# A change to a kernel

A Trainium2 kernel in Tile for eight cores. Each change is traced through the code before it is run; then its result is given, and at the end why.

## The inputs

From the reference program:

~~~python
D_MODEL = 2048
BATCH = 1
SEQ = 256
DEPTH = 2
HEAD_DIM = 128
N_A = DEPTH // 2
N_B = DEPTH - N_A
N_HEADS_A = 12
N_KV_A = 2
HPG_A = N_HEADS_A // N_KV_A
CMP_LEN = 32
CMP_STRIDE = 16
CMP_HIDDEN = 256
SLC_BLK = 64
N_SEL = 16
WIN_A = 512
Q_BLK_A = 64
DIL_CONFIGS = ((128, 1), (512, 4), (2048, 16))
N_DIL_GROUPS = len(DIL_CONFIGS)
DIL_HEADS = 4
N_KV_B = DIL_HEADS
Q_BLK_B = 128
N_MEM = 256
N_MEM_HEADS = 4
D_FF = -(-(8 * D_MODEL) // (3 * 256)) * 256
ROPE_THETA = 10000.0
EPS = 1e-6
NEG_INF = -1e30
TINY = 1e-30
A_Q = N_HEADS_A * HEAD_DIM
A_KV = 6 * N_KV_A * HEAD_DIM
A_GATE = 3 * N_HEADS_A
MEM_Q = N_MEM_HEADS * HEAD_DIM
A_IN = A_Q + A_KV + A_GATE + MEM_Q
A_OUT_IN = A_Q + MEM_Q
B_Q = N_DIL_GROUPS * DIL_HEADS * HEAD_DIM
B_IN = B_Q + MEM_Q
B_OUT_IN = DIL_HEADS * HEAD_DIM + MEM_Q
kernel_name = "yoco_nsa_dilated_mem_swiglu"
~~~

The reference program's inputs, by name, type and shape, before any split over the cores:

~~~text
x: bfloat16 [1, 256, 2048]
mem: bfloat16 [1, 256, 2048]
a_norm_attn: bfloat16 [1, 2048]
a_w_in: bfloat16 [1, 2048, 3620]
a_gate_bias: bfloat16 [1, 36]
a_cmp_pe_k: bfloat16 [1, 32, 128]
a_cmp_w1_k: bfloat16 [1, 4096, 256]
a_cmp_w2_k: bfloat16 [1, 256, 128]
a_cmp_pe_v: bfloat16 [1, 32, 128]
a_cmp_w1_v: bfloat16 [1, 4096, 256]
a_cmp_w2_v: bfloat16 [1, 256, 128]
a_norm_mem: bfloat16 [1, 2048]
a_w_mem_kv: bfloat16 [1, 2048, 1024]
a_w_out: bfloat16 [1, 2048, 2048]
a_norm_ffn: bfloat16 [1, 2048]
a_w_gate: bfloat16 [1, 2048, 5632]
a_w_up: bfloat16 [1, 2048, 5632]
a_w_down: bfloat16 [1, 5632, 2048]
kv_norm: bfloat16 [2048]
w_kv_shared: bfloat16 [2048, 1024]
b_norm_attn: bfloat16 [1, 2048]
b_w_in: bfloat16 [1, 2048, 2048]
b_norm_mem: bfloat16 [1, 2048]
b_w_mem_kv: bfloat16 [1, 2048, 1024]
b_w_out: bfloat16 [1, 1024, 2048]
b_norm_ffn: bfloat16 [1, 2048]
b_w_gate: bfloat16 [1, 2048, 5632]
b_w_up: bfloat16 [1, 2048, 5632]
b_w_down: bfloat16 [1, 5632, 2048]
final_norm: bfloat16 [2048]
~~~

## The kernel

This version passes the check below. Parts that the changes do not touch are left out, as marked.

~~~python
import numpy as np
import ml_dtypes
import concourse.bass as bass
from concourse import mybir
S8 = ("core_a", "core_b", "hbm")
BF = mybir.dt.bfloat16
H = mybir.dt.float16
HS = 1.0 / 16
F32 = mybir.dt.float32
ACT = mybir.ActivationFunctionType
OP = mybir.AluOpType
X = mybir.AxisListType.X
G8 = [list(range(8))]
D = 2048
KT = 16
T = 128
FF = 704
# ... lines 18 to 45 left out
def _consts():
# ... lines 47 to 51 left out
    for c in range(8):
        for h in range(2):
# ... lines 54 to 64 left out
            for g, (w, r) in enumerate(((128, 1), (512, 4), (2048, 16))):
# ... lines 66 to 71 left out
    for c in range(8):
        f = [c < 6, c not in (2, 3), c < 4]
        for i, v in enumerate(f):
# ... lines 75 to 82 left out
def kernel(tc, ins, outs):
    nc = tc.nc
    out = outs[0]
    V, A, P, PE = nc.vector, nc.scalar, nc.gpsimd, nc.tensor
# ... lines 87 to 94 left out
    with tc.sbuf_pool(name="sb", bufs=1) as sb, tc.sbuf_pool(name="wk", bufs=2) as wk, \
            tc.psum_pool(name="ps", bufs=1) as ps, tc.manual_schedule():
# ... lines 97 to 103 left out
        def ldw(o, i):
            depth = depths[0]
            d = nc.sync.dma_start(out=o, in_=i)
            if len(chain) >= depth:
                tc.add_manual_dep(d.ins, chain[-depth].ins.name, SY, reason="paced load")
            chain.append(d)
            return d
        def bank(name, dt=F32):
            return ps.tile([128, 512 if dt == F32 else 1024], dt, name=name, tag="b", bufs=8)
        early2 = sb.tile([128, 2 * KT * FF], BF, name="early2", tag="wgu")
        xin = [early2[:, D * h:D * h + D] for h in range(2)]
        ident = sb.tile([128, 128], BF, name="ident")
        gsrc0 = sb.tile([16, 128], BF, name="gsrc0")
        gsrc = sb.tile([86, 128], BF, name="gsrc")
# ... lines 118 to 126 left out
        lds(ident[:], id_d[:, :])
# ... lines 128 to 130 left out
        wkt = sb.tile([128, KT, 128], BF, name="wkt")
        ok_ = sp * 128 + ((sp + 2) // 8) * 256 + 1536
        ld(wkt[:], win[:, :, bass.ds(ok_, 128)])
        wv = sb.tile([128, KT, 64], BF, name="wv")
        ov = sp * 64 + (sp // 4) * 256 + 2304
        ld(wv[:], win[:, :, bass.ds(ov, 64)])
        pes = sb.tile([8, 128], BF, name="pes")
# ... lines 138 to 141 left out
        wq = sb.tile([128, KT, 256], BF, name="wq")
# ... lines 143 to 147 left out
        memin = [early[:, 8192 + 2048 * h:10240 + 2048 * h].bitcast(BF) for h in range(2)]
        for h in range(2):
            ldw(memin[h], ins["mem"][0, 128 * h:128 * h + 128, :])
        for i in range(3, 5):
            ld_gain(i)
        xo = wk.tile([128, 2, 256], BF, name="xo", tag="qc")
        w1 = sb.tile([128, 2, 4, 256], BF, name="w1")
        w2 = sb.tile([128, 2, 2, 128], BF, name="w2")
        for i, n in enumerate("kv"):
            ldw(w1[:, i], ins[f"a_cmp_w1_{n}"][0].rearrange("(l p) c -> p l c", p=128))
        wg = sb.tile([128, KT, 36], BF, name="wg")
        ldw(wg[:], win[:, :, 3072:3108])
        ld(xo[:], ins["x"][0, :, bass.ds(sp * 256, 256)].rearrange("(t p) c -> p t c", p=128))
        ld_gain(5)
        wmem = [sb.tile([128, KT, 128], BF, name="wmema", tag="wmem"), sb.tile([128, KT, 128], BF, name="wmemb", tag="wkt")]
        def load_wmem(l):
            src = ins["ab"[l] + "_w_mem_kv"][0].rearrange("(k p) c -> p k c", p=128)
            for k in range(0, KT, 4):
                ldw(wmem[l][:, k:k + 4], src[:, k:k + 4])
                if l == 0 and k == 4:
                    ld_gain(6)
                    ld_gain(7)
        def load_wout(l):
            kt = 16 if l == "a" else 8
            t = sb.tile([128, kt, 256], BF, name=f"wout{l}", tag="wq")
            src = ins[f"{l}_w_out"][0].rearrange("(k p) c -> p k c", p=128)
# ... lines 174 to 188 stand in the diff
            for k in range(5):
                for j in range(2):
                    ldw(wdt[:, k, 1024 * j:1024 * j + 1024], ds_[128 * k:128 * k + 128, 1024 * j:1024 * j + 1024])
            ldw(wdt[0:64, 5, :], ds_[640:704, :])
            return wdt
        load_wmem(0)
        gb = sb.tile([1, 36], BF, name="gb")
        ld(gb[:], ins["a_gate_bias"][:, :])
        hm = sb.tile([96, 6], F32, name="hm")
        ld(hm[:], hm_d[:, :])
        masks = sb.tile([128, MEND], BF, name="masks")
# ... lines 200 to 209 stand in the diff
        V.tensor_copy(identh[:], ident[:])
        ones_r = sb.tile([1, 128], BF, name="ones_r")
        V.memset(ones_r[:], 1.0)
        ones_c = sb.tile([128, 1], BF, name="ones_c")
        V.memset(ones_c[:], 1.0)
        mhalf = sb.tile([128, 1], F32, name="mhalf")
        V.memset(mhalf[:], -0.5)
        onesf = sb.tile([128, 128], F32, name="onesf")
        V.memset(onesf[:], 1.0)
        exp6 = sb.tile([32, 2, 96], F32, name="exp6")
        for h in range(2):
            V.tensor_copy(exp6[:, h].rearrange("p (a b) -> p a b", a=6), ident[0:32, 16 * h:16 * h + 16].unsqueeze(1).to_broadcast([32, 6, 16]))
        ones8 = onesf[0:8, :]
        def warm(n):
            p = bank("warm")
            for _ in range(n):
                PE.matmul(p[:, 0:512], lhsT=ident[:], rhs=ident[:].unsqueeze(1).to_broadcast([128, 4, 128]), start=True, stop=True)
# ... lines 227 to 231 left out
        def g_at_rows():
            tp = bank("tpg", BF)
            PE.transpose(tp[:, 0:16], gsrc0[:], ident[0:16, 0:16])
            V.tensor_copy(g_at[:], tp[:, 0:16])
        gains = sb.tile([128, 86], F32, name="gains")
        def gain_rows():
            tp = bank("tpg", BF)
            PE.transpose(tp[:, 0:86], gsrc[:], ident[0:86, 0:86])
            V.tensor_copy(gains[:], tp[:, 0:86])
        _, g_mem, g_kv, g_b, g_memb = (gains[:, 16 * i:16 * i + 16] for i in range(5))
        g_ffa, g_ffb, g_fin = (gains[:, 80 + 2 * i:82 + 2 * i] for i in range(3))
        def rope_base(i, h):
            t = wk.tile([128, 2, 128], F32, name="rt", tag="rt", bufs=4)
            tok = slice(128 * h, 128 * h + 128)
            P.tensor_scalar(out=t[:, 0], in0=cs[:, 0, tok], scalar1=fl[:, 2 * i:2 * i + 1], scalar2=fl[:, 2 * i + 1:2 * i + 2],
                            op0=OP.mult, op1=OP.add)
            P.tensor_scalar(out=t[:, 1], in0=cs[:, 1, tok], scalar1=fl[:, 2 * i:2 * i + 1], scalar2=None, op0=OP.mult)
            return t
        def rope_scale(t, rb):
            V.tensor_tensor(out=t[:], in0=t[:], in1=rb.unsqueeze(1).to_broadcast([128, 2, 128]), op=OP.mult)
        def bcast_col(col, dst):
            dgf = wk.tile([128, 128], F32, name="dgf", tag="rb", bufs=1)
            V.tensor_scalar(out=dgf[:], in0=ident[:], scalar1=col, scalar2=None, op0=OP.mult)
            p = bank("rbp")
            PE.matmul(p[:, 0:128], lhsT=onesf[:], rhs=dgf[:], start=True, stop=True)
            V.tensor_copy(dst, p[:, 0:128])
# ... lines 258 to 265 left out
        hT = [sb.tile([128, 2, T], F32, name=f"hT{h}") for h in range(2)]
        rxb, rxc, xb, rta = {}, {}, {}, {}
        def prep_x(h):
            tok = slice(128 * h, 128 * h + 128)
            ss = wk.tile([128, 4], F32, name="ssx")
            if h == 0:
                V.scalar_tensor_tensor(out=sqj.rearrange("p (k t) -> p k t", k=KT), in0=xin[h].rearrange("p (k t) -> p k t", k=KT), scalar=1.0,
                                       in1=xin[h].rearrange("p (k t) -> p k t", k=KT), op0=OP.mult, op1=OP.mult, accum_out=ss[:, 0:1])
            banks = []
            for j in range(2):
                tpx = bank("tpx", BF).rearrange("p (k t) -> p k t", k=8)
                for k in range(8):
                    PE.transpose(tpx[:, k], xin[h][:, 128 * (8 * j + k):128 * (8 * j + k) + 128], ident[:])
# ... lines 279 to 281 left out
            for k in range(KT):
                A.activation(out=xT[:, k, tok], in_=banks[k // 8][:, k % 8], func=ACT.Copy, scale=g_at[:, k:k + 1])
            xb[h] = (banks, ss)
        def prep_sq(h):
            A.activation(out=sqj.rearrange("p (k t) -> p k t", k=KT), in_=xin[h].rearrange("p (k t) -> p k t", k=KT), func=ACT.Square, accum_out=xb[h][1][:, 0:1])
        def prep_lo(h, k0, k1):
            tok = slice(128 * h, 128 * h + 128)
            for k in range(k0, k1):
                V.scalar_tensor_tensor(out=xlo[:, k, tok], in0=xb[h][0][k // 8][:, k % 8], scalar=g_at[:, k:k + 1], in1=xT[:, k, tok], op0=OP.mult, op1=OP.subtract)
        def prep_r1(h):
            ss = xb[h][1]
            rc_ = sb.tile([128, 1], F32, name=f"rxc{h}")
            V.tensor_scalar(out=ss[:, 1:2], in0=ss[:, 0:1], scalar1=1.0 / D, scalar2=EPS, op0=OP.mult, op1=OP.add)
            P.tensor_tensor(out=rc_[:], in0=ss[:, 1:2], in1=mhalf[:], op=OP.pow)
            rxc[h] = rc_
        def prep_r2(h):
            rb_ = wk.tile([128, 128], F32, name=f"rxb{h}", tag=f"r{h}", bufs=1)
# ... lines 299 to 302 left out
        def blend(pst, n, dst):
            tb = wk.tile([128, 256], H, name="blt", tag="blt", bufs=1)
            A.activation(out=tb[:, 0:n * 128], in_=pst, func=ACT.Copy)
            tq = bank("tpb", H)
            for i in range(n):
                PE.transpose(tq[:, 128 * i:128 * i + 128], tb[:, 128 * i:128 * i + 128], identh[:])
            V.tensor_scalar(out=dst, in0=tq[:, 0:n * 128], scalar1=fl[:, 5:6], scalar2=None, op0=OP.mult)
            V.scalar_tensor_tensor(out=dst, in0=tb[:, 0:n * 128], scalar=fl[:, 4:5], in1=dst, op0=OP.mult, op1=OP.add)
        def fold(t, g, dve=KT):
            for k in range(KT):
                if k < dve:
                    A.activation(out=t[:, k].bitcast(H), in_=t[:, k], func=ACT.Copy, scale=g[:, k:k + 1])
                else:
                    V.tensor_scalar(out=t[:, k].bitcast(H), in0=t[:, k], scalar1=g[:, k:k + 1], scalar2=None, op0=OP.mult)
                yield
        mshs = {}
        def mem_norm_a(h):
            tok = slice(128 * h, 128 * h + 128)
            src = memin[h]
            ss = wk.tile([128, 2], F32, name="ss")
            A.activation(out=sqj.rearrange("p (k t) -> p k t", k=KT), in_=src.rearrange("p (k t) -> p k t", k=KT), func=ACT.Square, accum_out=ss[:, 0:1])
            mshs[h] = ss
        def mem_norm_r(h):
            ss = mshs[h]
            V.tensor_scalar(out=ss[:, 1:2], in0=ss[:, 0:1], scalar1=1.0 / D, scalar2=EPS, op0=OP.mult, op1=OP.add)
            P.tensor_tensor(out=ss[:, 1:2], in0=ss[:, 1:2], in1=mhalf[:], op=OP.pow)
# ... lines 329 to 331 left out
        def mem_norm_c(h):
            tok = slice(128 * h, 128 * h + 128)
            sh = memin[h].bitcast(H)
            for j in range(2):
                tpx = bank("tph", H).rearrange("p (k t) -> p k t", k=8)
                for k in range(8):
                    PE.transpose(tpx[:, k], sh[:, 128 * (8 * j + k):128 * (8 * j + k) + 128], identh[:])
                A.activation(out=mT(h, j), in_=tpx, func=ACT.Copy)
        def mem_mm(l):
            p = bank("mkv")
# ... lines 342 to 345 left out
        def mem_kv(l, dst):
            blend(mem_mm(l)[:, 0:256], 2, dst)
        def rope(pst, n, tab):
            a = wk.tile([128, 2, 128], F32, name="ra", tag="ra")
            b = wk.tile([128, 2, 128], F32, name="rb", tag="rb", bufs=1)
            p3 = pst.rearrange("p (i t) -> p i t", i=n)
            co, si = (tab[:, j].unsqueeze(1).to_broadcast([128, n, 128]) for j in range(2))
            V.tensor_tensor(out=b[0:64, 0:n], in0=p3[64:128], in1=si[64:128], op=OP.mult)
            V.tensor_tensor(out=b[64:128, 0:n], in0=p3[0:64], in1=si[0:64], op=OP.mult)
            V.tensor_tensor(out=a[:, 0:n], in0=p3, in1=co, op=OP.mult)
            return a, b
        def bcast(cc, sem, o, i, **kw):
            inc = cc.remote_dma_broadcast_einops(o, i, remote_sem=sem, **kw)
            cc.wait_inc(sem, inc, acquire=[o])
        class Stat:
            def __init__(self, ssall, name):
                self.ss, self.name = ssall, name
            def a(self):
                p = bank("str")
                PE.matmul(p[:, 0:1], lhsT=self.ss, rhs=ones8[:, 0:1], start=True, stop=True)
# ... lines 366 to 377 stand in the diff
        def send_h(cc, sems, h, gain, dst, ssdst):
            hsrc = hT[h]
            hb = wk.tile([128, 2, T], H, name="hb", tag="hb", bufs=1)
            sqt = wk.tile([128, 2, T], BF, name="sqt", tag="sqt", bufs=1)
            if gain is None:
                V.tensor_scalar(out=hb[:], in0=hsrc[:], scalar1=HS, scalar2=None, op0=OP.mult)
            else:
                for f in range(2):
# ... lines 386 to 397 stand in the diff
                for k in range(nh):
# ... lines 399 to 465 stand in the diff
                                kk = 128 if k < 5 else 64
                                PE.matmul(p[:, 128 * i:128 * i + 128], lhsT=wdt[0:kk, k, c0:c0 + 128], rhs=act[0:kk, k],
                                          start=(k == 0 and i == 0), stop=(k == 5 and i == 3))
                    o = part[:, 4 * s4:4 * s4 + 4].rearrange("p a t -> p (a t)")
                    if s4 == 0:
                        A.activation(out=o, in_=p[:], func=ACT.Copy)
                    else:
                        V.tensor_copy(o, p[:])
                        bcast(cc, sems[f], dn[f], part[:], rearrange="R p S t -> S p R t")
                    yield
        def dn_fin(dn, h):
            p = bank("df")
            for f in range(2):
                for rr in range(8):
                    PE.matmul(p[:, 128 * f:128 * f + 128], lhsT=identh[:], rhs=dn[f][:, rr], start=(rr == 0), stop=(rr == 7))
            V.scalar_tensor_tensor(out=hT[h][:], in0=p[:, 0:256].rearrange("p (f t) -> p f t", f=2), scalar=1.0 / HS, in1=hT[h][:], op0=OP.mult, op1=OP.add)
        def mem_attn(qpads, kvm, osend, nh0):
            sc = bank("scm")
            for m in range(4):
                for i, qp in enumerate(qpads):
                    PE.matmul(sc[32 * m:32 * m + 32, 0:256], lhsT=qp[:, m], rhs=kvm[:, m, :], start=(i == 0), stop=(i == len(qpads) - 1))
            yield
            st = wk.tile([128, 4], F32, name="stm", tag="stm")
            V.reduce_max(out=st[:, 0:1], in_=sc[:, 0:256], axis=X)
            V.tensor_scalar(out=st[:, 1:2], in0=st[:, 0:1], scalar1=-SCALE, scalar2=None, op0=OP.mult)
            pm = wk.tile([128, 256], H, name="pmm", tag="pmm")
            A.activation(out=pm[:], in_=sc[:, 0:256], func=ACT.Exp, scale=SCALE, bias=st[:, 1:2], accum_out=st[:, 2:3])
            yield
# ... lines 494 to 496 left out
            pt = bank("ptm")
            for kt in range(2):
                PE.matmul(pt[:, 128 * kt:128 * kt + 128], lhsT=pm[:, 128 * kt:128 * kt + 128], rhs=dg[:], start=True, stop=True)
            yield
            pts = wk.tile([128, 2, 128], H, name="ptsm", tag="ptsm")
            A.activation(out=pts[:].rearrange("p a b -> p (a b)"), in_=pt[:, 0:256], func=ACT.Copy)
            po = bank("pom")
# ... lines 504 to 507 left out
            yield
            V.tensor_copy(osend[:, nh0:nh0 + 4, :].rearrange("p a b -> p (a b)"), po[:, 0:64])
        ba = {}
        for h in range(2):
            ba["q", h] = xtile("a", "q", h, [128, 8, 4, 16])
            ba["kv", h] = xtile("a", "kv", h, [128, 8, 2, 128])
            ba["v", h] = xtile("a", "v", h, [128, 8, 64])
            ba["o", h] = xtile("a", "o", h, [128, 8, 16, 16])
            ba["hg", h] = xtile("a", "hg", h, [128, 8, 2, T])
            ba["ss", h] = xtile("a", "ss", h, [8, T], F32)
            ba["hid", h] = xtile("a", "hid", h, [128, 8, 64])
        for f in range(2):
            ba["dn", 0, f] = xtile("a", f"dn{f}", 0, [128, 8, T])
        ba["h2", 0] = xtile("a", "h2", 0, [128, 8, 2, T])
        ba["ss2", 0] = xtile("a", "ss2", 0, [8, T], F32)
        ba["mem"] = sb.tile([128, 8, 256], H, name="mem_alla", tag="mem_all")
        def run(g):
            for _ in g:
                pass
# ... lines 527 to 530 left out
        with tc.collective(replica_groups=G8, shared_outs=[t[:] for t in ba.values()], sems=19) as cc:
            sem = iter(cc.sems)
# ... lines 533 to 538 left out
            warm(6)
            pkv = {}
            def kv_mm(h):
                tok = slice(128 * h, 128 * h + 128)
                p = bank("kvp")
                for i, xx in enumerate((xT, xlo)):
# ... lines 545 to 549 left out
            def kv_ev(h):
# ... lines 551 to 554 left out
                V.tensor_tensor(out=a[:, 0], in0=a[:, 0], in1=b[:, 0], op=OP.add)
                A.activation(out=kvs[:, 0], in_=a[:, 0], func=ACT.Copy)
                A.activation(out=vs[:], in_=p[:, 128:192], func=ACT.Copy, scale=rxc[h][:])
                yield
                V.tensor_tensor(out=kvs[:, 1], in0=a[:, 0], in1=kvs[:, 0], op=OP.subtract)
                bcast(cc, next(sem), ba["kv", h][:], kvs[:], repeat="R p w f -> S p R w f")
                bcast(cc, next(sem), ba["v", h][:], vs[:], repeat="R p f -> S p R f")
            pqa = {}
            def q_mm(h, heads=(0, 1)):
                tok = slice(128 * h, 128 * h + 128)
                if 0 in heads:
                    pqa[h] = bank("qp")
                p = pqa[h]
                for i in heads:
                    for j, xx in enumerate((xT, xlo)):
                        for k in range(KT):
                            PE.matmul(p[:, 128 * i:128 * i + 128], lhsT=wq[:, k, 128 * i:128 * i + 128], rhs=xx[:, k, tok], start=(k == 0 and j == 0), stop=(k == KT - 1 and j == 1))
            def q_ev(h):
# ... lines 573 to 575 left out
                V.tensor_tensor(out=a[:], in0=a[:], in1=b[:], op=OP.add)
                a4 = a[:].rearrange("p i (s t) -> p i s t", s=8)
                qv = qs[:].rearrange("p s w i t -> p w i s t")
                A.activation(out=qv[:, 0], in_=a4, func=ACT.Copy)
                yield
                V.tensor_tensor(out=qv[:, 1], in0=a4, in1=qv[:, 0], op=OP.subtract)
                bcast(cc, next(sem), ba["q", h][:], qs[:].rearrange("p s w i t -> p s (w i) t"), rearrange="R p S i t -> S p R i t")
            def gate_mm():
                xq = wk.tile([128, KT, 32], H, name="xq", tag="xq", bufs=1)
                for h in range(2):
                    V.tensor_tensor(out=xq[:, :, 16 * h:16 * h + 16], in0=xT[:, :, bass.ds(vp * 16 + 128 * h, 16)],
                                    in1=rxb[h][:, bass.ds(vp * 16, 16)].unsqueeze(1).to_broadcast([128, KT, 16]), op=OP.mult)
                p = bank("gps")
                for k in range(KT):
                    PE.matmul(p[0:32, 0:36], lhsT=xq[:, k], rhs=wg[:, k], start=(k == 0), stop=False)
                PE.matmul(p[0:32, 0:36], lhsT=ones_r[0:1, 0:32], rhs=gb[:], start=False, stop=True)
                g16 = wk.tile([32, 36], F32, name="g16", tag="g16", bufs=1)
                V.tensor_copy(g16[:], p[0:32, 0:36])
                return g16
            def gate_ev(g16):
                p = bank("gps2")
# ... lines 597 to 605 left out
            def comp_hid(h):
# ... lines 607 to 626 left out
                bcast(cc, next(sem), ba["hid", h][:], hs[:], repeat="R p f -> S p R f")
            def attn_a(h):
# ... lines 629 to 659 left out
                th = wk.tile([128, 64], F32, name="thc", tag="thc", bufs=1)
# ... lines 661 to 684 left out
                V.reduce_max(out=mx[:, :, 0], in_=sc2[0:96, 0:32].rearrange("p (g b) -> p g b", g=2)[:, :, 0:nblk], axis=X)
                V.tensor_scalar(out=ng, in0=st[:, 0:6], scalar1=-1e20, scalar2=-SCALE, op0=OP.max, op1=OP.mult)
                prs = []
                prt = wk.tile([96, 2, 2, 256], H, name="pr", tag="prt")
                pc = wk.tile([96, 2, 16], H, name="pc", tag="pc")
                for g in range(2):
                    pr = prt[:, g]
                    for br in range(2):
                        A.activation(out=pr[:, br, 0:n], in_=scs[g][0:96, br * n:br * n + n], func=ACT.Exp, scale=SCALE, bias=ng[:, 3 * g + 1 + br:3 * g + 2 + br], accum_out=den[:, 3 * g + 1 + br:3 * g + 2 + br])
                    A.activation(out=pc[:, g, 0:nblk], in_=sc2[0:96, 16 * g:16 * g + nblk], func=ACT.Exp, scale=SCALE, bias=ng[:, 3 * g:3 * g + 1], accum_out=den[:, 3 * g:3 * g + 1])
                    prs.append(pr)
                yield
# ... lines 697 to 701 left out
                pt2 = bank("ptc")
                for g in range(2):
                    dg = wk.tile([96, 3, 96], H, name="dg", tag="dg")
                    V.tensor_tensor(out=dg[:], in0=identh[0:96, 0:96].unsqueeze(1).to_broadcast([96, 3, 96]),
                                    in1=sca[:, 3 * g:3 * g + 3].unsqueeze(2).to_broadcast([96, 3, 96]), op=OP.mult)
                    pt = bank("pta")
# ... lines 708 to 713 left out
                    A.activation(out=pq[:, 0:2 * nk].rearrange("p a b -> p (a b)"), in_=pt[:, 0:192 * nk], func=ACT.Copy)
                    pts.append(pq)
                yield
                pcs = wk.tile([16, 192], H, name="pcs", tag="pcs", bufs=1)
                V.tensor_copy(pcs[0:nblk], pt2[0:nblk, 0:192])
                po = bank("poa")
                for g in range(2):
                    og = po[:, 96 * g:96 * g + 96]
                    for br in range(2):
                        for kt in range(nk):
                            i = br * nk + kt
                            r0 = 2 * g + 4 * br
                            PE.matmul(og, lhsT=ba["v", kt][:, r0:r0 + 2].rearrange("p r f -> p (r f)"), rhs=pts[g][:, i], start=(i == 0), stop=False)
                    PE.matmul(og, lhsT=vc[0:nblk, 128 * g:128 * g + 128], rhs=pcs[0:nblk, 96 * g:96 * g + 96], start=False, stop=True)
                yield
                V.tensor_copy(os_[:, 0:12, :].rearrange("p a b -> p (a b)"), po[:, 0:192])
            osa = [sb.tile([128, 16, 16], H, name=f"osend{h}") for h in range(2)]
            def attn_a_mem(h):
                yield from mem_attn([qpad[h][:, 0], qpad[h][:, 1]], ba["mem"], osa[h], 12)
            def steps(g, n):
                for _ in range(n):
                    next(g)
            def weave(main, side, every):
                for i, _ in enumerate(main):
# ... lines 738 to 745 left out
            run(e)
# ... lines 747 to 755 left out
            run(e)
# ... lines 757 to 762 left out
            run(e)
            gain_rows()
            tp = bank("tpp", BF)
            PE.transpose(tp[:, 0:8], pes[:], ident[0:8, 0:8])
# ... lines 767 to 770 left out
            steps(fm, 4)
# ... lines 772 to 775 left out
            warm(8)
            steps(fm, 3)
# ... lines 778 to 780 left out
            run(e)
            mem_norm_c(1)
            steps(fm, 9)
# ... lines 784 to 789 left out
            bcast(cc, next(sem), ba["mem"][:], mss[0][:], repeat="R p f -> S p R f")
# ... lines 791 to 798 left out
            for h in range(2):
                tpx = bank("tpx", BF).rearrange("p (k t) -> p k t", k=8)
                for f in range(2):
                    PE.transpose(tpx[:, f], xo[:, h, 128 * f:128 * f + 128], ident[:])
                V.tensor_copy(hT[h][:], tpx[:, 0:2])
            run(a0)
            next(m0)
            run(m0)
            bcast(cc, next(sem), ba["o", 0][:], osa[0][:], repeat="R p n t -> S p R n t")
            next(a1)
            warm(6)
            rtb = [(rope_base(2, h), rope_base(0, h)) for h in range(2)]
            wdna = load_dn("a")
            ld(masks[:, MB0:], mk_d[bass.ds(sp, 1)].rearrange("a p f -> p (a f)")[:, MB0:])
            winb = sb.tile([128, KT, 256], BF, name="winb", tag="xT")
            for k in range(0, KT, 4):
                ldw(winb[:, k:k + 4], ins["b_w_in"][0].rearrange("(k p) c -> p k c", p=128)[:, k:k + 4])
            wkvb = sb.tile([128, KT, 128], BF, name="wkvb", tag="wkt")
            for k in range(0, KT, 4):
# ... lines 818 to 828 stand in the diff
            steps(G, 1)
            run(a1)
            next(m1)
            steps(G, 1)
            run(m1)
# ... lines 834 to 840 stand in the diff
                for f in (fm, fm, fm, fm, fq, fq):
                    next(f, None)
            run(fm)
            mem_kv(1, mss[1][:])
            woutb = load_wout("b")
            dna = [ba["dn", 0, f] for f in range(2)]
            fk = fold(wkvb, g_kv, 8)
# ... lines 848 to 862 stand in the diff
        bb["h2a"] = xtile("a", "h2", 1, [128, 8, 2, T])
        bb["ss2a"] = xtile("a", "ss2", 1, [8, T], F32)
        bb["o"] = sb.tile([128, 2, 8, 8, 16], H, name="o_allb", tag="w1")
        for h in range(2):
            bb["q", h] = xtile("b", "q", h, [128, 8, 2, 16])
            bb["kv", h] = sb.tile([128, 8, 128], H, name=f"kv_allb{h}", tag=f"dn{h}_all0")
            bb["hg", h] = sb.tile([128, 8, 2, T], H, name=f"hg_allb{h}", tag=f"o_all{h}")
            bb["ss", h] = sb.tile([8, T], F32, name=f"ss_allb{h}", tag=f"ss_all{h}")
            bb["dn", h] = sb.tile([128, 2, 8, T], H, name=f"dn_allb{h}", tag=f"kv_all{h}")
            bb["h2", h] = sb.tile([128, 8, 2, T], H, name=f"h2_allb{h}", tag=("hg_all0", "h2_all0")[h])
            bb["ss2", h] = sb.tile([8, T], F32, name=f"ss2_allb{h}", tag=("ss2_all0", "ss2_b1")[h])
        bb["mem"] = sb.tile([128, 8, 256], H, name="mem_allb", tag="mem_all")
        sB = [Stat(ba["ss2", 0][:], "rB0"), Stat(bb["ss2a"][:], "rB1")]
        h2a = [ba["h2", 0], bb["h2a"]]
        pk, pq = {}, {}
        def mm_k(h):
            hin = h2a[h]
            pk[h] = bank("kvb")
            for k in range(KT):
                PE.matmul(pk[h][:, 0:128], lhsT=wkvb[:, k].bitcast(H), rhs=hin[:, k // 2, k % 2], start=(k == 0), stop=(k == KT - 1))
        def mm_q(h):
            hin = h2a[h]
            pq[h] = bank("qb")
# ... lines 886 to 888 left out
        def ev_k(h):
            tk = rtb[h][0]
            rope_scale(tk, sB[h].r[:])
            a, b = rope(pk[h][:, 0:128], 1, tk)
            V.tensor_tensor(out=a[:, 0], in0=a[:, 0], in1=b[:, 0], op=OP.add)
            kvs = wk.tile([128, 128], H, name="kvsb", tag="kvs")
            blend(a[:, 0], 1, kvs[:])
            bcast(cc, next(sem), bb["kv", h][:], kvs[:], repeat="R p f -> S p R f")
        def ev_q(h):
            tq = rtb[h][1]
            rope_scale(tq, sB[h].r[:])
            qs = wk.tile([128, 8, 2, 16], H, name="qs", tag="qs")
            a, b = rope(pq[h][:, 0:256], 2, tq)
            V.tensor_tensor(out=qs[:].rearrange("p s i t -> p i s t"), in0=a[:].rearrange("p i (s t) -> p i s t", s=8),
                            in1=b[:].rearrange("p i (s t) -> p i s t", s=8), op=OP.add)
            bcast(cc, next(sem), bb["q", h][:], qs[:], rearrange="R p S i t -> S p R i t")
        def attn_b(h):
            qa = bb["q", h]
# ... lines 907 to 911 left out
            kvt = [bb["kv", i] for i in range(nk)]
            scs = []
            st = wk.tile([128, 16], F32, name="stb", tag="stb")
            for g in range(3):
                sc = bank("scb")
                PE.matmul(sc[:, 0:n], lhsT=ident[:], rhs=masks[:, moff + g * n:moff + g * n + n], start=True, stop=False)
# ... lines 918 to 922 left out
            ma = mem_attn([qpadb[h][:, 12:16]], bb["mem"], os_, 4)
            next(ma)
            yield
            for g in range(3):
                V.reduce_max(out=st[:, g:g + 1], in_=scs[g][:, 0:n], axis=X)
            V.reduce_max(out=st[:, 3:4], in_=st[:, 0:3], axis=X)
            V.tensor_scalar(out=st[:, 4:5], in0=st[:, 3:4], scalar1=-1e20, scalar2=-SCALE, op0=OP.max, op1=OP.mult)
            pr = wk.tile([128, 3, 256], H, name="prb", tag="prt")
            for g in range(3):
                A.activation(out=pr[:, g, 0:n], in_=scs[g][:, 0:n], func=ACT.Exp, scale=SCALE, bias=st[:, 4:5], accum_out=st[:, 5 + g:6 + g])
            next(ma)
            yield
            V.reduce_sum(out=st[:, 8:9], in_=st[:, 5:8], axis=X)
# ... lines 936 to 938 left out
            pt = bank("ptd")
            for kt in range(nk):
                for g in range(3):
                    PE.matmul(pt[:, 128 * kt:128 * kt + 128], lhsT=pr[:, g, 128 * kt:128 * kt + 128], rhs=dg[:], start=(g == 0), stop=(g == 2))
            next(ma)
            yield
            pts = wk.tile([128, 2, 128], H, name="ptsm", tag="ptsm")
            A.activation(out=pts[:].rearrange("p a b -> p (a b)")[:, 0:n], in_=pt[:, 0:n], func=ACT.Copy)
            next(ma)
            po = bank("pod")
            for hh in range(4):
                for kt in range(nk):
                    PE.matmul(po[:, 16 * hh:16 * hh + 16], lhsT=kvt[kt][:, 4 + hh, :], rhs=pts[:, kt, 32 * hh:32 * hh + 16], start=(kt == 0), stop=(kt == nk - 1))
            yield
            for _ in ma:
                pass
            V.tensor_copy(os_[:, 0:4, :].rearrange("p a b -> p (a b)"), po[:, 0:64])
            bcast(cc, next(sem), bb["o"][:, h], os_[:], repeat="R p n t -> S p R n t")
        mm_k(0)
        sB[0].a()
        next(G)
        with tc.collective(replica_groups=G8, shared_outs=[t[:] for t in bb.values()], sems=23) as cc:
            sem = iter(cc.sems)
            sB[0].b()
            mm_q(0)
# ... lines 964 to 969 stand in the diff
            b0, b1 = attn_b(0), attn_b(1)
# ... lines 971 to 978 stand in the diff
            next(b0)
            next(Dn)
            next(b0)
            next(Dn)
# ... lines 983 to 1021 stand in the diff
                p = bank("str")
                PE.matmul(p[:, 0:1], lhsT=bb["ss2", h][:], rhs=ones8[:, 0:1], start=True, stop=True)
                rc = wk.tile([128, 2], F32, name="rc", tag="rc")
                V.tensor_scalar(out=rc[:, 0:1], in0=p[:, 0:1], scalar1=HS * HS / D, scalar2=HS * HS * EPS, op0=OP.mult, op1=OP.add)
                P.tensor_tensor(out=rc[:, 1:2], in0=rc[:, 0:1], in1=mhalf[:], op=OP.pow)
                for j in range(2):
                    tpx = bank("tpf", H).rearrange("p (k t) -> p k t", k=8)
                    for k in range(8):
                        kk = 8 * j + k
                        PE.transpose(tpx[:, k], bb["h2", h][:, kk // 2, kk % 2], identh[:])
                    o = wk.tile([128, 1024], BF, name="fo", tag="part")[:]
                    i_ = tpx.rearrange("p a b -> p (a b)")
                    if j == 0:
                        A.activation(out=o, in_=i_, func=ACT.Copy, scale=rc[:, 1:2])
                    else:
                        V.tensor_scalar(out=o, in0=i_, scalar1=rc[:, 1:2], scalar2=None, op0=OP.mult)
                    nc.sync.dma_start(out=out[0, 128 * h:128 * h + 128, 1024 * j:1024 * j + 1024], in_=o)
            steps(Dn, 2)
# ... lines 1040 to 1044 stand in the diff
~~~

## The check

Each version is built for the chip and then run in the instruction-level simulator with its race detector on. The run must end, and the outputs must be finite and agree with the reference within bounds. A version can fail by a data race, a semaphore race, a deadlock, NaN or inf, wrong values, a read of memory that it has not written, or a refusal by the build. The simulator fills memory that was never written with NaN and refuses most reads of bytes that still belong to an earlier tile. Tile gives a tile its slot at its first write; tiles of one tag take their slots in the order in which the code first writes them, while other ready work may be reordered; a deadlock over slots is found when the kernel is built. The race detector takes semaphore waits and drains, with what follows from them, as order. Queue order serves between TensorE's matmuls and transposes, except in the row-tile case below; on another engine it does not order a compute instruction's write after an earlier compute instruction's read, whatever the distance. It also counts as data races, when nothing orders them, two engines on one PSUM bank and 32-partition quadrant, reads included; two matmuls from different row tiles of one tiling mode into one bank and quadrant; and two Pool instructions in which different Q7 cores both read or both write the same 16 partitions, the cores being counted from each operand's start partition. A wait on an engine's compute instruction covers its earlier compute instructions. Most reads of SBUF or PSUM bytes last written under another tensor's name are refused, padding included.

## Change 1, to the kernel above

~~~diff
--- before.py
+++ after.py
@@ -174,15 +174,26 @@
             for k in range(0, kt, 4):
                 ldw(t[:, k:k + 4], src[:, k:k + 4])
             return t
-        def new_gu(l):
-            t = sb.tile([128, 2 * KT * FF], BF, name=f"wgu{l}", tag="wgu")
-            return t[:].rearrange("p (k c) -> p k c", k=KT)
-        def load_gu(l, t, k0, k1):
+        GU = {}
+        gu_off = {"X": 0, "G0": 384, "U0": 640, "G1": 896, "U1": 1152}
+        def new_gu():
+            t = sb.tile([128, 2 * KT * FF], BF, name="wgu", tag="wgu")
+            for n, o in gu_off.items():
+                c = 384 if n == "X" else 256
+                GU[n] = t[:, KT * o:KT * (o + c)].rearrange("p (k c) -> p k c", k=KT)
+        def gu_tile(mt, k):
+            n, i = {0: ("G0", 0), 1: ("G0", 1), 2: ("G1", 0), 3: ("G1", 1), 4: ("X", 0), 5: ("X", 1), 6: ("X", 2),
+                    7: ("U0", 0), 8: ("U0", 1), 9: ("U1", 0), 10: ("U1", 1)}[mt]
+            return GU[n][:, k, 128 * i:128 * i + 128]
+        def load_gu(l, *names):
             gs = ins[f"{l}_w_gate"][0].rearrange("(k p) c -> p k c", p=128)
             us = ins[f"{l}_w_up"][0].rearrange("(k p) c -> p k c", p=128)
-            for k in range(k0, k1, 2):
-                ldw(t[:, k:k + 2, 0:FF], gs[:, k:k + 2])
-                ldw(t[:, k:k + 2, FF:2 * FF], us[:, k:k + 2])
+            for n in names:
+                parts = {"X": ((0, gs, 512, 192), (192, us, 0, 192)), "G0": ((0, gs, 0, 256),), "G1": ((0, gs, 256, 256),),
+                         "U0": ((0, us, 192, 256),), "U1": ((0, us, 448, 256),)}[n]
+                for k in range(0, KT, 4):
+                    for o, src, c, w in parts:
+                        ldw(GU[n][:, k:k + 4, o:o + w], src[:, k:k + 4, c:c + w])
         def load_dn(l):
             wdt = sb.tile([128, 6, D], BF, name=f"wdown{l}", tag="wdown")
             ds_ = ins[f"{l}_w_down"][0]
@@ -200,10 +211,10 @@
         ldw(masks[:, 0:MB0], mk_d[bass.ds(sp, 1)].rearrange("a p f -> p (a f)")[:, 0:MB0])
         for i, n in enumerate("kv"):
             ld(w2[:, i], ins[f"a_cmp_w2_{n}"][0].rearrange("(t p) c -> p t c", p=128))
-        wgua = new_gu("a")
-        load_gu("a", wgua, 0, 4)
+        new_gu()
+        load_gu("a", "X", "G0")
         wouta = load_wout("a")
-        load_gu("a", wgua, 4, KT)
+        load_gu("a", "U0", "G1", "U1")
         depths[0] = 2
         load_wmem(1)
         identh = sb.tile([128, 128], H, name="identh")
@@ -366,12 +377,12 @@
                 rc = wk.tile([128, 2], F32, name="rcs", tag="rc")
                 V.tensor_scalar(out=rc[:, 0:1], in0=p[:, 0:1], scalar1=HS * HS / D, scalar2=HS * HS * EPS, op0=OP.mult, op1=OP.add)
                 P.tensor_tensor(out=rc[:, 1:2], in0=rc[:, 0:1], in1=mhalf[:], op=OP.pow)
-                self.dgf = wk.tile([128, 128], F32, name="dgf", tag="rb", bufs=1)
-                V.tensor_scalar(out=self.dgf[:], in0=ident[:], scalar1=rc[:, 1:2], scalar2=None, op0=OP.mult)
+                self.dgf = wk.tile([128, 512], H, name="dgf", tag="xq", bufs=1)[:].bitcast(F32)[:, 0:128]
+                V.tensor_scalar(out=self.dgf, in0=ident[:], scalar1=rc[:, 1:2], scalar2=None, op0=OP.mult)
             def b(self):
                 self.r = wk.tile([128, 128], F32, name=self.name, tag="r" + self.name[-1], bufs=1)
                 p = bank("rbp")
-                PE.matmul(p[:, 0:128], lhsT=onesf[:], rhs=self.dgf[:], start=True, stop=True)
+                PE.matmul(p[:, 0:128], lhsT=onesf[:], rhs=self.dgf, start=True, stop=True)
                 V.tensor_copy(self.r[:], p[:, 0:128])
         def xtile(l, n, h, shape, dt=H):
             return sb.tile(shape, dt, name=f"{n}_all{l}{h}", tag=f"{n}_all{h}")
@@ -386,12 +397,14 @@
                     V.tensor_scalar(out=hb[:, f], in0=hsrc[:, f], scalar1=gain[:, f:f + 1], scalar2=HS, op0=OP.mult, op1=OP.mult)
             A.activation(out=sqt[:], in_=hsrc[:], func=ACT.Square)
             bcast(cc, sems[0], dst, hb[:], repeat="R p f t -> S p R f t")
-            p = bank("sts")
-            for f in range(2):
-                PE.matmul(p[0:1, 0:T], lhsT=ones_c[:], rhs=sqt[:, f], start=(f == 0), stop=(f == 1))
-            s1 = wk.tile([1, T], F32, name="s1", tag="s1", bufs=1)
-            A.activation(out=s1[:], in_=p[0:1, 0:T], func=ACT.Copy)
-            bcast(cc, sems[1], ssdst, s1[:], repeat="R p f -> S (R p) f")
+            def sums():
+                p = bank("sts")
+                for f in range(2):
+                    PE.matmul(p[0:1, 0:T], lhsT=ones_c[:], rhs=sqt[:, f], start=(f == 0), stop=(f == 1))
+                s1 = wk.tile([1, T], F32, name="s1", tag="s1", bufs=1)
+                A.activation(out=s1[:], in_=p[0:1, 0:T], func=ACT.Copy)
+                bcast(cc, sems[1], ssdst, s1[:], repeat="R p f -> S (R p) f")
+            return sums
         def out_proj(h, o, w, nh):
             p = bank("op")
             for f in range(2):
@@ -399,67 +412,92 @@
                     PE.matmul(p[:, 128 * f:128 * f + 128], lhsT=w[:, k, 128 * f:128 * f + 128], rhs=o[:, :, k, :], start=(k == 0), stop=(k == nh - 1))
             V.tensor_tensor(out=hT[h][:], in0=hT[h][:], in1=p[:, 0:256].rearrange("p (f t) -> p f t", f=2), op=OP.add)
         acts = {}
-        def gu_gen(h, w, rhs, stat):
+        def gu_gen(h, rhs, stat):
             act = wk.tile([128, 6, T], H, name="act", tag="act")
             acts[h] = act
             bk = {}
-            def slot(mt):
-                n, i = {5: "U0", 6: "U1", 7: "U2", 8: "U3", 0: "G0", 1: "G1", 2: "G2", 3: "G3", 9: "W0", 10: "W1", 4: "W2"}[mt]
+            slots = {5: "U0", 6: "U1", 7: "U2", 8: "U3", 0: "G0", 1: "G1", 2: "G2", 3: "G3", 9: "W0", 4: "W2", 10: "Z0"}
+            def mm(mt):
+                n, i = slots[mt]
                 if n not in bk:
                     bk[n] = bank("gu" + n).rearrange("p (i t) -> p i t", i=4)
-                return bk[n][:, int(i)]
+                o = bk[n][:, int(i)]
+                for k in range(KT):
+                    PE.matmul(o, lhsT=gu_tile(mt, k), rhs=rhs[:, k // 2, k % 2], start=(k == 0), stop=(k == KT - 1))
             lo, hi, al = slice(0, 64), slice(64, 128), slice(0, 128)
-            for pr, mts in enumerate(((5, 0, 6, 1, 7), (2, 8, 3, 9), (4, 10))):
-                for mt in mts:
-                    if mt == 0:
-                        stat.a()
-                    if mt == 7:
-                        stat.b()
-                    o = slot(mt)
-                    for k in range(KT):
-                        PE.matmul(o, lhsT=w[:, k, 128 * mt:128 * mt + 128], rhs=rhs[:, k // 2, k % 2], start=(k == 0), stop=(k == KT - 1))
-                    if mt != mts[-1]:
-                        yield
-                r = stat.r
+            def mulr(o, i, sl, n, dst, f32):
+                rb = stat.r[sl].unsqueeze(1).to_broadcast([sl.stop - sl.start, n, 128])
+                if f32:
+                    V.tensor_tensor(out=o[dst], in0=i, in1=rb, op=OP.mult)
+                else:
+                    V.scalar_tensor_tensor(out=o[dst], in0=i, scalar=0.5 * HS, in1=rb, op0=OP.mult, op1=OP.mult)
+            def gate(parts):
                 gr = wk.tile([128, 2, T], F32, name="gr", tag="gr", bufs=2)
-                ur = wk.tile([128, 2, T], H, name="ur", tag="ur", bufs=1)
+                for o, i, sl, n in parts:
+                    mulr(gr[:, o:o + n], i, sl, n, sl, True)
+                if len(parts) == 2:
+                    V.tensor_scalar(out=gr[hi, 1], in0=stat.r[hi], scalar1=0.0, scalar2=None, op0=OP.mult)
                 th = wk.tile([128, 2, T], F32, name="th", tag="th", bufs=1)
-                U, G, W = bk["U"], bk["G"], bk.get("W")
-                def mulr(o, i, sl, n, dst, f32):
-                    rb = r[sl].unsqueeze(1).to_broadcast([sl.stop - sl.start, n, 128])
-                    if f32:
-                        V.tensor_tensor(out=o[dst], in0=i, in1=rb, op=OP.mult)
-                    else:
-                        V.scalar_tensor_tensor(out=o[dst], in0=i, scalar=0.5 * HS, in1=rb, op0=OP.mult, op1=OP.mult)
-                if pr == 0:
-                    mulr(gr, G[:, 0:2], al, 2, al, True)
-                    A.activation(out=th[:], in_=gr[:], func=ACT.Tanh, scale=0.5)
-                    mulr(ur, U[hi, 0:2], hi, 2, lo, False)
-                    mulr(ur, U[lo, 1:3], lo, 2, hi, False)
-                elif pr == 1:
-                    mulr(gr, G[:, 2:4], al, 2, al, True)
-                    A.activation(out=th[:], in_=gr[:], func=ACT.Tanh, scale=0.5)
-                    mulr(ur, U[hi, 2:4], hi, 2, lo, False)
-                    mulr(ur[:, 0:1], U[lo, 3:4], lo, 1, hi, False)
-                    mulr(ur[:, 1:2], W[lo, 0:1], lo, 1, hi, False)
-                else:
-                    V.tensor_scalar(out=gr[hi, 1], in0=r[hi], scalar1=0.0, scalar2=None, op0=OP.mult)
-                    mulr(gr[:, 0:1], W[:, 2:3], al, 1, al, True)
-                    mulr(gr[:, 1:2], U[lo, 0:1], lo, 1, lo, True)
-                    A.activation(out=th[:], in_=gr[:], func=ACT.Tanh, scale=0.5)
-                    V.tensor_scalar(out=ur[hi, 1], in0=r[hi], scalar1=0.0, scalar2=None, op0=OP.mult)
-                    mulr(ur, W[hi, 0:2], hi, 2, lo, False)
-                    mulr(ur[:, 0:1], W[lo, 1:2], lo, 1, hi, False)
-                V.scalar_tensor_tensor(out=gr[:], in0=th[:], scalar=1.0, in1=gr[:], op0=OP.add, op1=OP.mult)
-                V.tensor_tensor(out=act[:, 2 * pr:2 * pr + 2], in0=gr[:], in1=ur[:], op=OP.mult)
-                yield
+                A.activation(out=th[:], in_=gr[:], func=ACT.Tanh, scale=0.5)
+                return gr, th
+            def silu(out, g):
+                V.scalar_tensor_tensor(out=out, in0=g[1][:], scalar=1.0, in1=g[0][:], op0=OP.add, op1=OP.mult)
+            def new_ur():
+                return wk.tile([128, 2, T], H, name="ur", tag="ur", bufs=1)
+            mm(5)
+            yield
+            stat.a()
+            mm(6)
+            yield
+            mm(4)
+            yield
+            stat.b()
+            mm(0)
+            yield
+            mm(1)
+            G, U, W = bk["G"], bk["U"], bk["W"]
+            g0 = gate([(0, G[:, 0:2], al, 2)])
+            yield
+            mm(7)
+            silu(g0[0][:], g0)
+            g2 = gate([(0, W[:, 2:3], al, 1), (1, U[lo, 0:1], lo, 1)])
+            yield
+            mm(8)
+            ur = new_ur()
+            mulr(ur, U[hi, 0:2], hi, 2, lo, False)
+            mulr(ur, U[lo, 1:3], lo, 2, hi, False)
+            V.tensor_tensor(out=act[:, 0:2], in0=g0[0][:], in1=ur[:], op=OP.mult)
+            silu(act[:, 4:6], g2)
+            yield
+            mm(2)
+            yield
+            mm(3)
+            g1 = gate([(0, G[:, 2:4], al, 2)])
+            ur = new_ur()
+            mulr(ur, U[hi, 2:4], hi, 2, lo, False)
+            mulr(ur[:, 0:1], U[lo, 3:4], lo, 1, hi, False)
+            silu(g1[0][:], g1)
+            yield
+            mm(9)
+            mulr(ur[:, 1:2], W[lo, 0:1], lo, 1, hi, False)
+            V.tensor_tensor(out=act[:, 2:4], in0=g1[0][:], in1=ur[:], op=OP.mult)
+            ur = new_ur()
+            mulr(ur[:, 0:1], W[hi, 0:1], hi, 1, lo, False)
+            yield
+            mm(10)
+            Z = bk["Z"]
+            mulr(ur[:, 0:1], Z[lo, 0:1], lo, 1, hi, False)
+            mulr(ur[:, 1:2], Z[hi, 0:1], hi, 1, lo, False)
+            V.tensor_tensor(out=act[:, 4], in0=act[:, 4], in1=ur[:, 0], op=OP.mult)
+            V.tensor_tensor(out=act[lo, 5], in0=act[lo, 5], in1=ur[lo, 1], op=OP.mult)
+            yield
         def dn_gen(cc, dn, sems, h, wdt):
             act = acts[h]
             for f in range(2):
                 part = wk.tile([128, 8, T], H, name="part", tag="part")
                 for s4 in range(2):
                     p = bank("dn")
-                    for ks in (range(5), (5,)):
+                    for ks in (range(4), (4,), (5,)):
                         for i in range(4):
                             c0 = 256 * (4 * s4 + i) + 128 * f
                             for k in ks:
@@ -818,11 +856,12 @@
                 ldw(wkvb[:, k:k + 4], ins["w_kv_shared"].rearrange("(k p) c -> p k c", p=128)[:, k:k + 4])
             next(m1)
             out_proj(0, ba["o", 0], wouta, 16)
-            send_h(cc, [next(sem), next(sem)], 0, g_ffa, ba["hg", 0][:], ba["ss", 0][:])
+            fs = send_h(cc, [next(sem), next(sem)], 0, g_ffa, ba["hg", 0][:], ba["ss", 0][:])
+            fs()
             next(a1)
             next(m1)
             sA = [Stat(ba["ss", h][:], f"rA{h}") for h in range(2)]
-            G = gu_gen(0, wgua, ba["hg", 0], sA[0])
+            G = gu_gen(0, ba["hg", 0], sA[0])
             steps(G, 1)
             next(a1)
             next(m1)
@@ -834,7 +873,9 @@
             bcast(cc, next(sem), ba["o", 1][:], osa[1][:], repeat="R p n t -> S p R n t")
             steps(G, 4)
             out_proj(1, ba["o", 1], wouta, 16)
-            send_h(cc, [next(sem), next(sem)], 1, g_ffa, ba["hg", 1][:], ba["ss", 1][:])
+            fs = send_h(cc, [next(sem), next(sem)], 1, g_ffa, ba["hg", 1][:], ba["ss", 1][:])
+            next(G)
+            fs()
             fm = fold(wmem[1], g_memb, 8)
             fq = fold(winb, g_b, 8)
             for _ in G:
@@ -848,15 +889,19 @@
             for _ in dn_gen(cc, [t[:] for t in dna], [next(sem), next(sem)], 0, wdna):
                 for f in (fq, fq, fk, fk, fk):
                     next(f, None)
-            G = gu_gen(1, wgua, ba["hg", 1], sA[1])
+            G = gu_gen(1, ba["hg", 1], sA[1])
             for _ in range(3):
                 next(G)
                 next(fk, None)
             dn_fin(dna, 0)
-            send_h(cc, [next(sem), next(sem)], 0, None, ba["h2", 0][:], ba["ss2", 0][:])
+            fs = send_h(cc, [next(sem), next(sem)], 0, None, ba["h2", 0][:], ba["ss2", 0][:])
             run(fq)
             run(fk)
-            steps(G, 3)
+            load_gu("b", "X")
+            next(G)
+            fs()
+            steps(G, 2)
+            load_gu("b", "G0")
         bb = {}
         for f in range(2):
             bb["dna", f] = xtile("a", f"dn{f}", 1, [128, 8, T])
@@ -964,6 +1009,7 @@
             ev_k(0)
             next(G)
             ev_q(0)
+            load_gu("b", "U0")
             next(G)
             bcast(cc, next(sem), bb["mem"][:], mss[1][:], repeat="R p f -> S p R f")
             next(G)
@@ -971,8 +1017,7 @@
             next(b0)
             run(G)
             next(b0)
-            wgub = new_gu("b")
-            load_gu("b", wgub, 0, KT)
+            load_gu("b", "G1", "U1")
             dnat = [bb["dna", f] for f in range(2)]
             Dn = dn_gen(cc, [t[:] for t in dnat], [next(sem), next(sem)], 1, wdna)
             next(Dn)
@@ -983,39 +1028,49 @@
             run(b0)
             next(Dn)
             out_proj(0, bb["o"][:, 0], woutb, 8)
-            send_h(cc, [next(sem), next(sem)], 0, g_ffb, bb["hg", 0][:], bb["ss", 0][:])
-            run(Dn)
+            fs = send_h(cc, [next(sem), next(sem)], 0, g_ffb, bb["hg", 0][:], bb["ss", 0][:])
             wdnb = load_dn("b")
             dn_fin(dnat, 1)
-            send_h(cc, [next(sem), next(sem)], 1, None, bb["h2a"][:], bb["ss2a"][:])
-            warm(5)
+            fs()
+            fs = send_h(cc, [next(sem), next(sem)], 1, None, bb["h2a"][:], bb["ss2a"][:])
+            warm(4)
+            fs()
+            warm(4)
+            sF = [Stat(bb["ss", h][:], f"rA{h}") for h in range(2)]
+            G = gu_gen(0, bb["hg", 0], sF[0])
+            steps(G, 1)
             mm_k(1)
             sB[1].a()
+            next(G)
+            sB[1].b()
             mm_q(1)
-            sB[1].b()
             ev_k(1)
+            next(G)
             ev_q(1)
-            sF = [Stat(bb["ss", h][:], f"rA{h}") for h in range(2)]
-            G = gu_gen(0, wgub, bb["hg", 0], sF[0])
-            steps(G, 3)
+            next(G)
+            next(b1)
+            next(G)
             next(b1)
             steps(G, 2)
             next(b1)
-            steps(G, 2)
+            next(G)
             next(b1)
-            steps(G, 1)
-            next(b1)
-            steps(G, 1)
+            next(G)
             run(b1)
             run(G)
             out_proj(1, bb["o"][:, 1], woutb, 8)
-            send_h(cc, [next(sem), next(sem)], 1, g_ffb, bb["hg", 1][:], bb["ss", 1][:])
+            fs = send_h(cc, [next(sem), next(sem)], 1, g_ffb, bb["hg", 1][:], bb["ss", 1][:])
             dnb = [[bb["dn", h][:, f] for f in range(2)] for h in range(2)]
-            run(dn_gen(cc, dnb[0], [next(sem), next(sem)], 0, wdnb))
-            G = gu_gen(1, wgub, bb["hg", 1], sF[1])
+            Dn = dn_gen(cc, dnb[0], [next(sem), next(sem)], 0, wdnb)
+            next(Dn)
+            fs()
+            run(Dn)
+            G = gu_gen(1, bb["hg", 1], sF[1])
             steps(G, 4)
             dn_fin(dnb[0], 0)
-            send_h(cc, [next(sem), next(sem)], 0, g_fin, bb["h2", 0][:], bb["ss2", 0][:])
+            fs = send_h(cc, [next(sem), next(sem)], 0, g_fin, bb["h2", 0][:], bb["ss2", 0][:])
+            next(G)
+            fs()
             run(G)
             Dn = dn_gen(cc, dnb[1], [next(sem), next(sem)], 1, wdnb)
             def final(h):
@@ -1040,5 +1095,6 @@
             final(0)
             run(Dn)
             dn_fin(dnb[1], 1)
-            send_h(cc, [next(sem), next(sem)], 1, g_fin, bb["h2", 1][:], bb["ss2", 1][:])
+            fs = send_h(cc, [next(sem), next(sem)], 1, g_fin, bb["h2", 1][:], bb["ss2", 1][:])
+            fs()
             final(1)
~~~

### Trace

1. Hunks in order.
 - `new_gu`/`load_gu`/`gu_tile`: one tile of tag `wgu` serves both layers, split into blocks X, G0, U0, G1, U1.
 - Early loads: X and G0 go before `wouta`, the rest after.
 - `Stat.a/b`: `dgf` moves from tag `rb` to tag `xq` (1024 B, fp32 view).
 - `send_h`: the sum of squares becomes a deferred `sums()`.
 - `gu_gen`: new tile order, a fourth bank `Z`, `act` used as a temporary.
 - `dn_gen`: k order becomes 0-3, 4, 5.
 - Layer A end: `load_gu("b", ...)` runs in pieces beside `gu_gen(1)`.
 - Layer B: `run(Dn)` is gone, G starts before `mm_k(1)`, and several `fs()` are delayed.

2. Weight blocks. Offsets are 0, 384, 640, 896 and 1152, and 1152+256=1408=2*FF, so the tile is filled exactly. Old tile mt covered columns 128mt of gate|up. X holds gate 512..703 then up 0..191: piece 0 is gate 512..639 (mt 4), piece 1 is gate 640..703 plus up 0..63 (mt 5), piece 2 is up 64..191 (mt 6). U0 starts at up 192 (mt 7, 8), U1 at 448 (mt 9, 10). The map in `gu_tile` agrees with all eleven.

3. Does a layer-B load overwrite columns that `gu_gen(1)` still needs? Its yields are mm 5, 6, 4, 0, 1, 7, 8, 2, 3, 9, 10. Three `next(G)` finish 5, 6, 4, and then `load_gu("b", "X")` comes. `next(G)` and `steps(G, 2)` finish 0, 1, 7, then G0 is loaded. The `next(G)` after `sB[0].a()` does 8, the one after `ev_k(0)` does 2, then U0 (7, 8) is loaded. Two more do 3 and 9, `run(G)` does 10, then G1 and U1 are loaded. Each load follows the last layer-A reader in the code, and Tile tracks the WAR dependency on the shared tile, so each DMA waits for the matmuls. Every such wait points backwards, to matmuls written before the load.

4. Row pairing in `gu_gen`. Chunks 0, 1: `U[hi, 0:2]` gives up 0..63 and 128..191; `U[lo, 1:3]` gives 64..127 and 192..255. Chunks 2, 3: `U[hi, 2:4]`, `U[lo, 3:4]` and `W[lo, 0:1]` give 256..319, 384..447, 320..383, 448..511. Chunk 4 takes `W[hi]` (512..575) and `Z[lo]` (576..639); chunk 5 takes `Z[hi]` (640..703). The gate for 4 and 5 is `W[:, 2:3]` and `U[lo, 0:1]`. All match.

5. Unwritten reads? `gr[hi, 1]` is filled by `r*0.0` before the Tanh reads all of `gr`. `silu(act[:, 4:6], g2)` then writes both columns fully, zero in `act[hi, 5]`; the later product touches `act[lo, 5]` and `ur[lo, 1]`, both written. `dn_gen` reads only 64 rows at k=5. Each VectorE instruction has at most one PSUM input, and the SBUF partner of each shifted product starts on the same partition as its PSUM input.

6. Pool tags inside `gu_gen`. `gr` has two slots: g0 and g2 are last read in the mm(8) step, g1 is written in the mm(3) step. `th` has one slot: `silu(g0[0][:], g0)` precedes the second gate, and `silu(act[:, 4:6], g2)` precedes the third. `ur` has one: each is consumed by a `tensor_tensor` before the next `new_ur()`. No holder is overtaken.

7. PSUM content. Each mm is a complete group with its own `start`. The Trainium skill's PSUM page says `first_mm` clears bits over the bank, not data, so finished columns survive. VectorE reads of U beside mm(8) writes into the same bank are serialized by Tile's bank tracking. `dn_gen` still begins with k=0, i=0 and ends with k=5, i=3; the other columns find their bits cleared and overwrite at k=0.

8. Banks, eight slots. Worst printed place is layer B: after mm(0), U, W and G are live; `next(b1)` adds three `scb` and one `scm`, giving 7. `next(G)` (mm 1) opens none, and the second `next(b1)` reads those four out. Later `ptd` and `ptm` make 5, and Z appears when U and G are done. Lines 907-922 are partly left out. In layer A, U alone stands beside `a1`, then U and W beside `m1`, no more than the former U and G.

9. Single slot `xq`. In layer B `sB[1].a()` writes dgf1; the following `next(G)` runs `stat.a()` of `sF[0]`, writing dgf2 to the same slot, before `sB[1].b()` has read dgf1. Does that lock? VectorE's dgf2 write waits for release of dgf1, that is, for the `rbp` matmul in `sB[1].b()`. TensorE before that matmul has the `str` matmul and mm(6). The `str` matmul needs `ss`, already sent by `fs()`; mm(6) needs `hg` and X. None needs a VectorE result behind dgf2. The `rbp` bank is the next tile of tag `b` after `str`, and only U, `kvb` and the two `str` tiles can be live. So TensorE proceeds, dgf1 is released, dgf2 gets its slot.

10. Is it also schedulable at build? The slot is given at the first write, and TensorE's work may go ahead of VectorE's blocked write; the `rbp` matmul is ready as soon as dgf1 exists and the TensorE work before it has gone. The order of first writes within `xq` (dgf1, dgf2) is kept. No cycle. The values also stay apart: `self.dgf` is per object. `r` tags differ (`r1` for rB1, `r0` for rA0).

11. dgf view: 512 halves bitcast to 256 floats, 128 used; the same 128 are written and read, so residue of `xq` is never read. The tile is the same size as `xq`, so space does not grow.

12. Deferred sums. Each `fs` is called before the name is rebound: hg0 of layer B after `dn_fin(dnat, 1)`, then h2a. `sqt` and `s1` have one slot; `sqt` is read in each `fs()` before the next `send_h`. Every Stat reader follows its `fs()`: `sF[0].a()` after the hg0 sums, `sB[1].a()` after h2a, `sF[1]` after the `fs()` within Dn. Both semaphores are still taken at the call, so the counts 19 and 23 stand.

13. Removed `run(Dn)`: Dn has four yields, and four `next(Dn)` precede, the fourth yield following the second bcast. Nothing was left to run, so `load_dn("b")` and `dn_fin` still come after all its work.

14. b1: four `next` and a `run`, matching its four yields. `G` in layer A: 1+1+1+4, then one, then three in the loop; `run(fm)`, `run(fq)` and `run(fk)` finish the folds.

15. Weighing: the riskiest new access is the second `dgf` in tag `xq` while the first is unread. It is closed by `PE.matmul(p[:, 0:128], lhsT=onesf[:], rhs=self.dgf, ...)` depending on nothing behind the blocked write. The layer-B loads into the live `wgu` tile are closed by the yield count. The forecast is a pass, with slot deadlock as the residual risk.

Verdict before the run: it passes the check (chance of passing: 77 in 100).

### Result

The version passed the check.

## Why change 1 passed

A near version deadlocked:

~~~text
concourse.bass_interp.DeadlockException: Deadlock detected!
Tile rb_2508 (needed by I-2509, InstTensorTensor from kernel.py::364) is waiting for a slot of tag 'rb' (without tag= or offset=, a tile's tag is its name) of pool 'wk' (bufs=1); all of that tag's slots are held by dgf_2451.
If the tiles on a line above must be live at the same time, raise bufs= for their tag or give some of them another tag.
Core 0, ins I-2510, InstTensorTensor from kernel.py::365 deadlocked waiting for instruction I-2509, InstTensorTensor from kernel.py::364 to start in instruction I-2510
[cut]
~~~

From that version to this one:

~~~diff
--- before.py
+++ after.py
@@ -378,10 +378,10 @@
                 V.tensor_scalar(out=rc[:, 0:1], in0=p[:, 0:1], scalar1=HS * HS / D, scalar2=HS * HS * EPS, op0=OP.mult, op1=OP.add)
                 P.tensor_tensor(out=rc[:, 1:2], in0=rc[:, 0:1], in1=mhalf[:], op=OP.pow)
-                self.dgf = wk.tile([128, 128], F32, name="dgf", tag="rb", bufs=1)
-                V.tensor_scalar(out=self.dgf[:], in0=ident[:], scalar1=rc[:, 1:2], scalar2=None, op0=OP.mult)
+                self.dgf = wk.tile([128, 512], H, name="dgf", tag="xq", bufs=1)[:].bitcast(F32)[:, 0:128]
+                V.tensor_scalar(out=self.dgf, in0=ident[:], scalar1=rc[:, 1:2], scalar2=None, op0=OP.mult)
             def b(self):
                 self.r = wk.tile([128, 128], F32, name=self.name, tag="r" + self.name[-1], bufs=1)
                 p = bank("rbp")
-                PE.matmul(p[:, 0:128], lhsT=onesf[:], rhs=self.dgf[:], start=True, stop=True)
+                PE.matmul(p[:, 0:128], lhsT=onesf[:], rhs=self.dgf, start=True, stop=True)
                 V.tensor_copy(self.r[:], p[:, 0:128])
         def xtile(l, n, h, shape, dt=H):
~~~

The likeliest break is the life of `dgf` between `Stat.a` and `Stat.b` in layer B. The `next(G)` after `sB[1].a()` runs `stat.a()` of `sF[0]`, which writes a second `dgf`. Its reader, the `rbp` matmul of `sF[0].b()`, stands two G steps later, behind `mm(4)`. In between comes `ev_k(1)`, whose `rope` allocates `b` with `tag="rb", bufs=1`.

In the near version `dgf` shared tag `rb`. The message says the `rb` tile of an InstTensorTensor waits while `dgf_2451` holds the only slot. Counted back from line 378 in the diff above, line 364 is the first product of `rope`. The message does not name the caller, but of the printed calls of `rope` only those in `ev_k(1)` and `ev_q(1)` stand between a `stat.a()` and its `stat.b()`, and `ev_k(1)` comes first; so the holder is the `dgf` of `sF[0]`. The transposes of `blend` in `ev_k(1)` need `rope`'s result and precede the releasing matmul on TensorE, so a circle closes. The kernel before the change ran `ev_k(1)` and `ev_q(1)` before `gu_gen(0)` began, so no `dgf` was pending there.

In the passing version `tag="xq"` takes `dgf` out of `rope`'s way. The two `dgf` tiles still share one slot, but the first is freed by the `rbp` matmul in `sB[1].b()`, which needs nothing behind the second's write. The rule, one slot per tag at `bufs=1`, comes from the code and the message.

On a chip. No chip run of this version is shown, and a pass in the simulator leaves that open.

The trace in hindsight. Step 9 decided it: the second `dgf` waits only for `sB[1].b()`'s matmul, and the pass agrees. The trace did not ask why `dgf` left tag `rb`: `ev_k(1)`'s `rope` falls between `sF[0]`'s `stat.a()` and `stat.b()`, and needs a tag that `dgf` no longer holds. Steps 9 to 11 test only the new tag. The recounts hold: 11 yields of `gu_gen`, 4 of Dn, 7 banks, 1024 B for `xq`. Steps 8 and 14 rest partly on left-out lines of `attn_b`; the pass settles the bank doubt and the doubt over a slot circle in `xq`.

To carry over. When a generator is woven so that a one-buffer tile is written in one step and read in a later one, list every other allocation of that tag between the two, and check that neither they nor anything queued behind their first writes on the same engine feeds the releasing read or an instruction queued ahead of it.
